# A change to a kernel

A Trainium2 kernel in raw Bass. Each change is traced through the code before it is run; then its result is given, and at the end why.

## The inputs

From the reference program:

~~~python
D_MODEL = 1024
BATCH = 1
SEQ = 512
DEPTH = 2
GRID_W = 64
CTX_LEN = 256
EPS = 1e-6
ADA_SCALE = 0.5
HEAD_DIM = 128
BLOCK = 128
A_Q_HEADS = 8
A_KV_HEADS = 2
A_REP = A_Q_HEADS // A_KV_HEADS
WINDOW = 128
B_Q_HEADS = 8
B_KV_HEADS = 2
B_REP = B_Q_HEADS // B_KV_HEADS
ROPE_THETA = 10000.0
A_Q = A_Q_HEADS * HEAD_DIM
A_KV = A_KV_HEADS * HEAD_DIM
B_Q = B_Q_HEADS * HEAD_DIM
B_KV = B_KV_HEADS * HEAD_DIM
ATTN_SPLITS = [A_Q, A_KV, A_KV, A_Q, B_Q, B_KV, B_KV, B_Q]
ATTN_IN = sum(ATTN_SPLITS)
ATTN_WIDTH = A_Q + B_Q
D_INNER = 2 * D_MODEL
SSM_HEAD_DIM = 64
SSM_HEADS = D_INNER // SSM_HEAD_DIM
SSM_GROUPS = 8
D_STATE = 128
D_CONV = 3
SSM_CHUNK = 128
CONV_DIM = D_INNER + 2 * SSM_GROUPS * D_STATE
SSM_SPLITS = [D_INNER, CONV_DIM, 2 * SSM_HEADS]
SSM_IN = sum(SSM_SPLITS)
kernel_name = "hybrid_ctx_prefix_attn_ssd_backbone"
_drawn_inputs = setup_inputs
def setup_inputs(seed: int = 0) -> dict:
    key = jax.random.key(seed)
    ks = jax.random.split(key, 24)
    na = (DEPTH + 1) // 2
    ns = DEPTH // 2
    nrm = lambda k, shape, scale: jax.random.normal(k, shape, jnp.float32) * scale
    dt0 = jnp.exp(jax.random.uniform(ks[16], (ns, 2, SSM_HEADS), jnp.float32, math.log(1e-3), math.log(1e-1)))
    return {
        "x": nrm(ks[0], (BATCH, SEQ, D_MODEL), 1.0),
        "c": nrm(ks[1], (BATCH, D_MODEL), 1.0),
        "ctx": nrm(ks[2], (BATCH, CTX_LEN, D_MODEL), 1.0),
        "c_ctx": nrm(ks[3], (D_MODEL,), 1.0),
        "w_ada": nrm(ks[4], (DEPTH, D_MODEL, 3 * D_MODEL), ADA_SCALE * D_MODEL ** -0.5),
        "b_ada": nrm(ks[5], (DEPTH, 3 * D_MODEL), 0.01),
        "norm_pre": 1.0 + nrm(ks[6], (DEPTH, D_MODEL), 0.05),
        "norm_post": 1.0 + nrm(ks[7], (DEPTH, D_MODEL), 0.05),
        "attn_w_in": nrm(ks[8], (na, D_MODEL, ATTN_IN), D_MODEL ** -0.5),
        "attn_w_out": nrm(ks[9], (na, ATTN_WIDTH, D_MODEL), ATTN_WIDTH ** -0.5),
        "attn_sink": nrm(ks[10], (na, A_Q_HEADS), 0.5),
        "attn_q_norm": 1.0 + nrm(ks[11], (na, HEAD_DIM), 0.05),
        "attn_k_norm": 1.0 + nrm(ks[12], (na, HEAD_DIM), 0.05),
        "ssm_w_in": nrm(ks[13], (ns, D_MODEL, SSM_IN), D_MODEL ** -0.5),
        "ssm_conv_w": nrm(ks[14], (ns, D_CONV, CONV_DIM), D_CONV ** -0.5),
        "ssm_conv_b": nrm(ks[15], (ns, CONV_DIM), 0.01),
        "ssm_dt_bias": dt0 + jnp.log(-jnp.expm1(-dt0)),
        "ssm_a_log": jnp.log(jax.random.uniform(ks[17], (ns, 2, SSM_HEADS), jnp.float32, 1.0, 16.0)),
        "ssm_d": 1.0 + nrm(ks[18], (ns, SSM_HEADS), 0.1),
        "ssm_norm": 1.0 + nrm(ks[19], (ns, D_INNER), 0.05),
        "ssm_w_out": nrm(ks[20], (ns, D_INNER, D_MODEL), D_INNER ** -0.5),
    }
def setup_inputs(seed=0):
    import zlib
    import numpy as np
    out = dict(_drawn_inputs(seed))
    spreads = {}
    factors = {'b_ada': 2.812,
     'norm_post': 2.793,
     'attn_sink': 8.0,
     'attn_q_norm': 8.0,
     'attn_k_norm': 8.0,
     'ssm_conv_b': 8.0,
     'ssm_d': 4.044,
     'ssm_norm': 4.054}
    for name, (base, spread) in spreads.items():
        noise = np.random.default_rng([zlib.crc32(name.encode()), seed]).standard_normal(out[name].shape)
        drawn = base * np.exp(spread * noise) if base else spread * noise
        out[name] = __import__('jax').numpy.asarray(drawn.astype(out[name].dtype))
    for name, factor in factors.items():
        out[name] = (out[name] * factor).astype(out[name].dtype)
    return out
~~~

## The kernel

This version passes the check below. Parts that the changes do not touch are left out, as marked.

~~~python
import concourse.bass as bass
from concourse import mybir
from contextlib import ExitStack
P = 128
D_MODEL, SEQ, CTX = 1024, 512, 256
TOK = CTX + SEQ
TT = TOK // P
CT = CTX // P
KT = D_MODEL // P
EPS = 1e-6
HEADS = 16
GROUPS = 4
SCALE = P ** -0.5
NR = 4
ADA = 3 * KT
ADA_EARLY = 2 * KT
MASKED = -float(2 ** 100)
SSM_GROUPS = 8
# ... lines 19 to 24 left out
def column_places():
    at, where = 0, {}
    for name, n in (("b_ada", 2 * ADA), ("pre", 2 * KT), ("post", 2 * KT), ("conv_w", 3 * 32), ("conv_b", 32),
                    ("ssm_norm", 16), ("q_norm", 1), ("k_norm", 1)):
        where[name] = (at, at + n)
        at += n
    return where, at
# ... lines 32 to 38 left out
def build(nc, io):
    f32, f32r = mybir.dt.float32, mybir.dt.float32r
    ALU, ACT, AX = mybir.AluOpType, mybir.ActivationFunctionType, mybir.AxisListType
    PE_, V_, A_, G_ = nc.tensor, nc.vector, nc.scalar, nc.gpsimd
    ds = bass.ds
    keep = ExitStack()
    def sbuf(stack, name, shape, dt=f32):
        return stack.enter_context(nc.sbuf_tensor(name, shape, dt))
    def psum(name, shape):
        return keep.enter_context(nc.psum_tensor(name, shape, f32))
    def sem(name):
        return keep.enter_context(nc.semaphore(name))
    def f(ap):
        return ap.bitcast(f32)
    wraw = sbuf(keep, "wraw", [P, NR, KT, P])
# ... lines 54 to 62 stand in the diff
    mod = sbuf(keep, "mod", [P, 2 * ADA, 2])
    gain = sbuf(keep, "gain", [P, 2, KT, 2])
    ssq = sbuf(keep, "ssq", [P, 4, 8])
    vvar = sbuf(keep, "vvar", [P, 4, 8])
    rstd = sbuf(keep, "rstd", [P, 4, 8])
    half = sbuf(keep, "half", [P, 8])
    nothing = sbuf(keep, "nothing", [P, 1])
    gcolx = sbuf(keep, "gcolx", [P, 2, KT, 2])
    psL = [psum("psL0", [P, 512]), psum("psL1", [P, 512])]
    psC = psum("psC", [P, 512])
    psS = psum("psS", [P, 1024])
    psT = psum("psT", [P, 1024])
# ... lines 75 to 86 stand in the diff
        costab = sbuf(s, "costab", [P, SEQ])
        sintab = sbuf(s, "sintab", [P, SEQ])
        maskr = sbuf(s, "maskr", [P, 2, P], f32r)
        Khi = sbuf(s, "Khi", [P, GROUPS, TOK], f32r)
        Klo = sbuf(s, "Klo", [P, GROUPS, TOK], f32r)
# ... lines 92 to 114 left out
    ph.close()
    ph = ExitStack()
    X1 = sbuf(ph, "X1", [P, TT, D_MODEL])
    with ExitStack() as s:
        Yhi = sbuf(s, "Yhi", [P, HEADS, TOK], f32r)
        Ylo = sbuf(s, "Ylo", [P, HEADS, TOK], f32r)
        Yraw = sbuf(s, "Yraw", [P, 2, TOK])
        Yo = sbuf(s, "Yo", [P, TT, D_MODEL])
        grow = sbuf(s, "grow", [P, 2, D_MODEL])
        dg = sbuf(s, "dg", [P, KT, P])
        junk1 = sbuf(s, "junk1", [P, 512])
    h1hi = sbuf(ph, "h1hi", [P, KT, TOK], f32r)
    h1lo = sbuf(ph, "h1lo", [P, KT, TOK], f32r)
    with ExitStack() as s:
        XN = sbuf(s, "XN", [P, TT, D_MODEL])
        HS1 = sbuf(s, "HS1", [P, 2, TOK])
        junk2 = sbuf(s, "junk2", [P, D_MODEL])
# ... lines 132 to 134 left out
    at = 0
    for name, n in (("U", 3 * TOK + SEQ), ("sz", LT * GW), ("E", DIRS * GH * P), ("y1", 2 * GW), ("y2", GW),
                    ("y3", GW), ("yg", GW)):
        places[name] = x1flat[:, at:at + n]
        at += n
# ... lines 140 to 183 left out
    ph.close()
    ph = ExitStack()
    X2 = sbuf(ph, "X2", [P, TT, D_MODEL])
    with ExitStack() as s:
        Y1hi = sbuf(s, "Y1hi", [P, HEADS, SEQ], f32r)
        Y1lo = sbuf(s, "Y1lo", [P, HEADS, SEQ], f32r)
        Y1raw = sbuf(s, "Y1raw", [P, 2, SEQ])
        Yo1 = sbuf(s, "Yo1", [P, LT, D_MODEL])
        grow1 = sbuf(s, "grow1", [P, D_MODEL])
        junk3 = sbuf(s, "junk3", [P, 512])
        dg1 = sbuf(s, "dg1", [P, KT, P])
    s_small = sem("small_loaded")
    s_x = [sem(f"x_loaded{t}") for t in range(TT)]
    s_w = [sem(f"raw_weights_loaded{i}") for i in range(NR)]
    s_const = sem("constants_made")
    s_whi, s_wlo, s_wused = sem("weight_hi"), sem("weight_lo"), sem("weight_used")
    s_ada = sem("modulation_tile_done")
    s_c = sem("silu_c_step")
# ... lines 202 to 228 left out
    NW_KV = 2 * GROUPS
    W_HEAD0 = NW_KV
    W_OUT0 = NW_KV + 2 * HEADS
    USES_ADA = ADA_EARLY // NR
    USES_HEAD0 = USES_ADA + NW_KV // NR
    USES_OUT0 = USES_HEAD0 + HEADS
    LATE_PER = 2 * GROUPS
# ... lines 236 to 238 left out
    W_OUT1 = W_SSM + 4 + 6 * SSM_GROUPS - 4
    USES_SSM = USES_OUT0 + 2 * KT // NR
    TRI_STEPS = 11
    Q_OUT1 = W_OUT1 - W_SSM
    USES_OUT1 = USES_SSM + Q_OUT1 // 3
    BLOCKS = TT
    PAIRS = TT // 2
    SLOTS = GROUPS * BLOCKS
    LATEC = TOK
    def col(name, i=0, n=1):
        a = COLS[name][0] + i
        return cols[:, a:a + n]
    s_x1s = sem("x1_stored")
    s_dt, s_dtp, s_rows1, s_tri = sem("dt_step"), sem("dt_projected"), sem("rows_loaded"), sem("triangles")
    s_aa, s_cum = sem("a_split"), sem("running_sums")
    s_pc, s_pl = sem("tile_ctx_projected"), sem("tile_lat_projected")
    s_cmc, s_cml = sem("conv_mid_ctx"), sem("conv_mid_lat")
# ... lines 256 to 280 left out
        return gtap[:, j, i:i + 1]
    def ssm_w(q):
        return W_SSM + q
    def bcast2(ap, n):
        return ap.unsqueeze(2).broadcast_to([P, n, 2])
# ... lines 286 to 299 stand in the diff
        sp.dma_start(sintab[:], io["sin"]).then_inc(s_tab, 16)
# ... lines 301 to 307 stand in the diff
        def head_loads(j, first):
            for c in range(2):
                sp.wait_ge(s_wlo, 5 + c if first else W_HEAD0 + 2 * (j - 1) + c + 1)
                sp.dma_start(wraw[:, c], io["w_in"][NW_KV + 2 * j + c]).then_inc(s_w[c], 16)
            for c in range(2):
# ... lines 313 to 319 stand in the diff
            sp.wait_ge(s_yst, 16 * j + STORED)
            sp.dma_start(io["y_spill"][j], Yst[:, par, :]).then_inc(s_yst, 16)
        head_loads(0, True)
        head_loads(1, False)
        with sp.Fori(0, (HEADS - 2) // 2) as i:
            for e in range(2):
                head_loads(2 * i + 2 + e, False)
                y_store(2 * i + e, e)
        for c in range(NR):
# ... lines 329 to 335 stand in the diff
        y_store(HEADS - 1, 1)
        sp.wait_ge(s_pv, 3 * HEADS)
        sp.wait_ge(s_y, 3 * HEADS)
        for t in range(TT):
            sp.dma_start(X1[:, t, :], io["xc"][t]).then_inc(s_xr, 16)
        for c in range(NR, 2 * KT):
            sp.wait_ge(s_wlo, W_OUT0 + c - NR + 1)
            sp.dma_start(wraw[:, c % NR], io["w_out0"][c]).then_inc(s_w[c % NR], 16)
        sp.wait_ge(s_wlo, W_OUT0 + 2 * KT)
        sp.dma_start(wraw[:, NR - 1, :, 0:2 * SSM_HEADS], io["w_dt"]).then_inc(s_w[NR - 1], 16)
        def tile_load(q, q3):
            sp.wait_ge(s_wlo, W_SSM + q - 2 if not (isinstance(q, int) and q < 3) else W_OUT0 + 2 * KT - 3 + q)
            sp.dma_start(wraw[:, q3], io["w_ssm"][q]).then_inc(s_w[q3], 16)
# ... lines 349 to 351 left out
        for t in range(LT):
            sp.dma_start(io["x1_spill"][t], X1[:, CT + t, :]).then_inc(s_x1s, 16)
        tile_load(2, 2)
        sp.wait_ge(s_hl, KT + KT)
        sp.dma_start(rows1[:], io["rows"][8:NROWS].partition_broadcast(P)).then_inc(s_rows1, 16)
# ... lines 357 to 360 left out
        def y1_store(g):
            sp.wait_ge(s_yte, LT * (g + 1))
            sp.wait_ge(s_y1st, 16 * g + 16)
            sp.dma_start(io["y1_spill"][g], YT[:]).then_inc(s_y1st, 16)
# ... lines 365 to 370 left out
        def out1_load(c):
            if c < NR - 1:
                sp.wait_ge(s_wlo, W_OUT1 - 2 + c)
            elif c == NR - 1:
                sp.wait_ge(s_wlo, W_DT + 1)
            else:
                sp.wait_ge(s_wlo, W_OUT1 + c - NR + 1)
            sp.dma_start(wraw[:, c % NR], io["w_out1"][c]).then_inc(s_w[c % NR], 16)
        for c in range(NR):
# ... lines 380 to 382 left out
        for t in range(LT):
            sp.dma_start(X2[:, t, :], io["x1_spill"][t]).then_inc(s_x2, 16)
        for c in range(NR, 2 * KT):
            out1_load(c)
        for t in range(LT):
            sp.wait_ge(s_res, 2 * TT + 2 * t + 2)
            sp.dma_start(io["out"][t], X2[:, t, :]).then_inc(s_out, 16)
# ... lines 390 to 398 left out
    def due(s, light, heavy):
        for hs in range(GROUPS):
            if s == hs * BLOCKS + (heavy if hs == GROUPS - 1 else light):
# ... lines 402 to 415 left out
    def free_hi_lo(eng, w, par, tile):
        if isinstance(w, int) and w < 2:
            return
        if isinstance(w, int) and W_DT + 2 > w >= W_OUT0 + 2:
# ... lines 420 to 422 left out
    @block.scalar
    def _(act):
        def weight_hi(tile, par, slot, use):
            w = 2 * tile + par
# ... lines 427 to 434 stand in the diff
                act.wait_ge(s_ssq, t)
            A_.activation(junk0[:], X0[:, t, :], ACT.Square, accum_out=ssq[:, 0, t:t + 1]).then_inc(s_ssq, 1)
        act.wait_ge(s_rstd, 1)
        for t in range(TT):
            A_.activation(X0[:, t, :], X0[:, t, :], ACT.Copy, scale=rstd[:, 0, t:t + 1]).then_inc(s_xn, 1)
        act.wait_ge(s_gain, 1)
        for k in range(KT):
# ... lines 442 to 444 left out
            ps = (psS, psT)[k % 2]
            A_.activation(HS0[:, k % 2, 0:CTX], ps[:, 0:CTX], ACT.Identity, bias=mod[:, k, 1:2],
                          scale=gain[:, 0, k, 1:2])
            A_.activation(HS0[:, k % 2, CTX:TOK], ps[:, CTX:TOK], ACT.Identity, bias=mod[:, k, 0:1],
                          scale=gain[:, 0, k, 0:1]).then_inc(s_hs, 1)
        def q_ctx(e, norm, scale):
            act.wait_ge(s_qc, e + 1)
            if not (isinstance(e, int) and e == 0):
# ... lines 453 to 455 left out
            A_.activation(QR[:, 0:CTX], psC[:, 0:CTX], ACT.Identity, scale=scale).then_inc(s_qcev, 1)
        def q_lat(e, norm, scale):
# ... lines 458 to 460 left out
            A_.activation(QR[:, CTX:TOK], psL[0][:, :], ACT.Identity, scale=scale).then_inc(s_qlev, 1)
# ... lines 462 to 464 left out
        def gate_ctx(e):
            act.wait_ge(s_gc, e + 1)
            A_.activation(TH[:, 0:CTX], psC[:, 0:CTX], ACT.Tanh, scale=0.5).then_inc(s_thc, 1)
        def gate_lat(e):
            act.wait_ge(s_gl, e + 1)
            A_.activation(TH[:, CTX:TOK], psL[1][:, :], ACT.Tanh, scale=0.5).then_inc(s_thl, 1)
        act.wait_ge(s_hl, KT)
        for w in range(2):
            weight_hi(0, w, w, USES_ADA + 1)
        for g in range(GROUPS):
            norm = g >= 2
# ... lines 476 to 489 stand in the diff
            if norm:
                act.wait_ge(s_kn, g - 1)
            else:
                act.wait_ge(s_rope, g + 1)
# ... lines 494 to 499 left out
        for c in range(2):
            weight_hi(W_HEAD0 // 2 + 1, c, c, USES_HEAD0 + 2)
        def attention(r, last):
            for s in range(SLOTS + 3):
                n = SLOTS * r + s
                if (hs := due(s, 6, 8)) is not None and not (last and hs == GROUPS - 1):
                    gate_lat(GROUPS + GROUPS * r + hs + 1)
                if s < SLOTS:
                    hs, b = s // BLOCKS, s % BLOCKS
# ... lines 509 to 513 left out
                    A_.activation(PR[:, s % 2, a:TOK], psS[:, a:TOK], ACT.Exp, bias=nmax[:, s % 2:s % 2 + 1],
                                  scale=SCALE if banded else rq[:, hs % 2, b:b + 1],
                                  accum_out=esum[:, s % 2:s % 2 + 1]).then_inc(s_ex, 1)
# ... lines 517 to 519 left out
                if 1 <= s <= SLOTS:
                    pb = (s - 1) % BLOCKS
                    lo, hi, a = window(pb, (s - 1) // BLOCKS < 2)
# ... lines 523 to 525 left out
                    A_.activation(PThi[:, a // P:TT, (pb % 2) * P:(pb % 2 + 1) * P],
                                  psT[:, a:TOK].rearrange("p (t q) -> p t q", q=P), ACT.Copy).then_inc(s_pth, 1)
# ... lines 528 to 533 left out
                if (hs := due(s, 4, 5)) is not None and not (last and hs == GROUPS - 1):
                    gate_ctx(GROUPS + GROUPS * r + hs + 1)
                    q_hi(GROUPS + GROUPS * r + hs + 1, (hs + 1) % 2)
                    weight_hi(W_HEAD0 // 2 + GROUPS * r + hs + 2, 0, 0, USES_HEAD0 + GROUPS * r + hs + 3)
                if (hs := due(s, 7, 8)) is not None and not (last and hs == GROUPS - 1):
                    weight_hi(W_HEAD0 // 2 + GROUPS * r + hs + 2, 1, 1, USES_HEAD0 + GROUPS * r + hs + 3)
        with act.Fori(0, HEADS // GROUPS - 1) as r:
            attention(r, False)
        attention(HEADS // GROUPS - 1, True)
        def y_load(k):
# ... lines 544 to 546 left out
            act.dma_start(Yraw[:, k % 2, :], io["y_spill"][k]).then_inc(s_yld[k % 2], 16)
        act.wait_ge(s_y, PAIRS * HEADS)
        act.wait_ge(s_yst, 16 * HEADS + STORED)
        y_load(0)
        y_load(1)
        for nh in range(2):
            for c in range(KT):
                w = W_OUT0 + nh * KT + c
                if w >= W_OUT0 + 2:
                    weight_hi(w // 2, w % 2, (w - W_OUT0) % NR, USES_OUT0 + (w - W_OUT0) // NR + 1)
# ... lines 557 to 562 left out
                if nh == 0 and c in (5, 7):
                    v = (c - 5) // 2
                    act.wait_ge(s_gr4, KT * (v + 1))
                    A_.activation(grow[:, v, :], psT[:, :], ACT.Copy).then_inc(s_gre, 1)
            for t in range(TT):
# ... lines 568 to 570 left out
                A_.activation(junk1[:], Yo[:, t, nh * 512:(nh + 1) * 512], ACT.Square, accum_out=ssq[:, 1 + nh, t:t + 1]).then_inc(s_sq2, 1)
        for t in range(TT):
# ... lines 573 to 575 left out
            A_.activation(junk2[:], X1[:, t, :], ACT.Square, accum_out=ssq[:, 0, t:t + 1]).then_inc(s_ssq, 1)
        act.wait_ge(s_rstd, 3)
        act.wait_ge(s_gain, 2)
        for t in range(TT):
            A_.activation(XN[:, t, :], X1[:, t, :], ACT.Copy, scale=rstd[:, 2, t:t + 1]).then_inc(s_xn, 1)
        for k in range(KT):
# ... lines 582 to 585 left out
            A_.activation(HS1[:, k % 2, 0:CTX], ps[:, 0:CTX], ACT.Identity, bias=mod[:, ADA + k, 1:2],
                          scale=gain[:, 1, k, 1:2])
            A_.activation(HS1[:, k % 2, CTX:TOK], ps[:, CTX:TOK], ACT.Identity, bias=mod[:, ADA + k, 0:1],
                          scale=gain[:, 1, k, 0:1]).then_inc(s_hs, 1)
        H2_ = 2 * SSM_HEADS
        def ssm_hi(q, q3, q2):
            act.wait_ge(s_w[q3], 16 * (USES_SSM + 1) + 16 * q)
            A_.activation(whi[:, q2], wraw[:, q3], ACT.Copy).then_inc(s_whi, 1)
        act.wait_ge(s_w[NR - 1], 16 * (USES_SSM + 1))
        out_chunk_done(act, 2 * KT - 2)
        A_.activation(whi[:, 0, :, 0:H2_], wraw[:, NR - 1, :, 0:H2_], ACT.Copy).then_inc(s_whi, 1)
# ... lines 597 to 618 left out
        def conv_ctx(g, i):
            act.wait_ge(s_pc, 3 * g + i + 1)
            A_.activation(U[i][:, 0:CTX], psC[:, 0:CTX], ACT.Identity, bias=tap(3, i),
                          scale=tap(1, i)).then_inc(s_cmc, 1)
        def conv_lat(g, i):
            act.wait_ge(s_pl, 4 * g + i + 1)
            A_.activation(lat(U[i], i), psL[i % 2][:, :], ACT.Identity, bias=tap(3, i),
                          scale=tap(1, i)).then_inc(s_cml, 1)
        def conv_tanh(g, i, first=False):
# ... lines 628 to 631 left out
            A_.activation(CTH[:, 0:SEQ if i == 3 else TOK], U[i], ACT.Tanh).then_inc(s_cth, 1)
# ... lines 633 to 646 left out
        def squares(g, c):
            act.wait_ge(s_yg, LT * g + c + 1)
            A_.activation(y1[:, 0:GW], yg, ACT.Square, accum_out=yss[:, 0:1]).then_inc(s_yq, 1)
        def y_norm(g, c):
            act.wait_ge(s_yr, LT * g + c + 1)
            A_.activation(ynm[:], yg, ACT.Copy, scale=yrs[:, 0:1]).then_inc(s_yn, 1)
        def y_out(g, c):
# ... lines 654 to 657 left out
            for i in range(2):
                last = A_.activation(YT[:, i, c * P:(c + 1) * P], psV[:, i * P:(i + 1) * P], ACT.Copy,
                                     scale=gnorm[:, i:i + 1])
# ... lines 661 to 670 left out
        def ssd(g, last):
# ... lines 672 to 685 left out
            A_.activation(thz[:], psS[:, :], ACT.Tanh, scale=0.5).then_inc(s_tz, 1)
            if not last:
                ssm_hi(2 * g + 2, 1, 0)
            else:
                for c in range(2):
                    act.wait_ge(s_w[c], 16 * (USES_OUT1 + 1))
                    A_.activation(whi[:, (W_OUT1 + c) % 2], wraw[:, c], ACT.Copy).then_inc(s_whi, 1)
# ... lines 693 to 742 left out
        def y1_load(k):
            if k >= 2:
                act.wait_ge(s_yl, HEADS + k - 1)
            act.wait_ge(s_y1st, 16 * (k // 2 + 1) + 16)
            act.dma_start(Y1raw[:, k % 2, :], io["y1_spill"][k // 2, :, k % 2, :]).then_inc(s_y1ld[k % 2], 16)
# ... lines 748 to 750 left out
        for nh in range(2):
            for c in range(KT):
                i = nh * KT + c
                if i >= 2:
                    act.wait_ge(s_w[i % NR], 16 * ((USES_OUT1 if i % NR < 3 else USES_SSM + 1) + i // NR + 1))
                    out1_chunk_done(act, i - 2)
                    A_.activation(whi[:, (W_OUT1 + i) % 2], wraw[:, i % NR], ACT.Copy).then_inc(s_whi, 1)
                if nh == 0:
                    for k in (2 * c, 2 * c + 1):
                        act.wait_ge(s_y1ld[k % 2], 16 * (k // 2 + 1))
                        A_.activation(Y1hi[:, k, :], Y1raw[:, k % 2, :], ACT.Copy).then_inc(s_yh, 1)
                        if 1 <= k < HEADS - 1:
                            y1_load(k + 1)
                if nh == 0 and c == 5:
                    act.wait_ge(s_gr1, KT)
                    A_.activation(grow1[:], psT[:, :], ACT.Copy).then_inc(s_gre1, 1)
            for t in range(LT):
                act.wait_ge(s_yo, 2 * TT + nh * LT + t + 1)
                if nh or t:
                    act.wait_ge(s_sq2, 2 * TT + nh * LT + t)
                A_.activation(junk3[:], Yo1[:, t, nh * 512:(nh + 1) * 512], ACT.Square,
                              accum_out=ssq[:, 1 + nh, t:t + 1]).then_inc(s_sq2, 1)
# ... lines 773 to 785 stand in the diff
                                ALU.add, ALU.mult).then_inc(s_gain, 1)
        for k in range(KT):
            dve.wait_ge(s_hs, k + 1)
            V_.tensor_copy(hhi[:, k, :], HS0[:, k % 2, :]).then_inc(s_hh, 1)
            dve.wait_ge(s_hh, k + 1)
            V_.tensor_tensor(hlo[:, k, :], HS0[:, k % 2, :], f(hhi[:, k, :]), ALU.subtract).then_inc(s_hl, 1)
        H2 = P // 2
        def rope(e):
# ... lines 794 to 800 left out
            V_.tensor_tensor(x, T1[:], T2[:], ALU.add).then_inc(s_rope, 1)
        def variance(u, factor=1.0):
            dve.wait_ge(s_nq, u + 1)
            V_.tensor_scalar(vq[:], psV[:, 0:TT], factor / P, factor * EPS, ALU.mult,
                             ALU.add).then_inc(s_vq, 1)
        def gate(e, par, part):
            if part == 0:
                dve.wait_ge(s_thc, e + 1)
                V_.scalar_tensor_tensor(SG[:, par, 0:CTX], TH[:, 0:CTX], 1.0, psC[:, 0:CTX], ALU.add,
                                        ALU.mult).then_inc(s_sgc, 1)
            else:
                dve.wait_ge(s_thl, e + 1)
                V_.scalar_tensor_tensor(SG[:, par, CTX:TOK], TH[:, CTX:TOK], 1.0, psL[1][:, :], ALU.add,
# ... lines 814 to 816 left out
        for g in range(GROUPS):
# ... lines 818 to 826 left out
            V_.tensor_tensor(Vlo[:, :, vals], psT[:, 0:TOK].rearrange("p (t d) -> p t d", t=TT),
                             f(Vhi[:, :, vals]), ALU.subtract).then_inc(s_vlo, 1)
            if g >= 2:
                dve.wait_ge(s_rkb, g - 1)
                dve.wait_ge(s_rope, g + 1)
                V_.tensor_tensor(QR[:], QR[:], psT[:, 0:TOK], ALU.mult).then_inc(s_kn, 1)
# ... lines 833 to 837 left out
        def attention(r, last):
            for s in range(SLOTS + 3):
                n = SLOTS * r + s
# ... lines 841 to 846 left out
                if s < SLOTS:
                    hs, b = s // BLOCKS, s % BLOCKS
# ... lines 849 to 861 left out
                if s < SLOTS:
                    hs, b = s // BLOCKS, s % BLOCKS
                    if hs < 2:
                        dve.wait_ge(s_es, 2 * BLOCKS * r + s + 1)
                        dve.wait_ge(s_ex, n + 1)
                        V_.tensor_tensor(eall[:, p], esum[:, p], esink[:, p], ALU.add).then_inc(s_ea, 1)
                        dve.wait_ge(s_ea, 2 * BLOCKS * r + s + 1)
                        V_.reciprocal(rinv[:, p], eall[:, p]).then_inc(s_ri, 1)
                    else:
                        dve.wait_ge(s_ex, n + 1)
                        V_.reciprocal(rinv[:, p], esum[:, p]).then_inc(s_ri, 1)
# ... lines 873 to 878 stand in the diff
                    pb = (s - 1) % BLOCKS
                    lo, hi, a = window(pb, (s - 1) // BLOCKS < 2)
                    q = slice((pb % 2) * P, (pb % 2 + 1) * P)
                    dve.wait_ge(s_pth, n)
                    V_.tensor_tensor(PTlo[:, a // P:TT, q], psT[:, a:TOK].rearrange("p (t q) -> p t q", q=P),
                                     f(PThi[:, a // P:TT, q]), ALU.subtract).then_inc(s_ptl, 1)
                if s >= 3 and s % 2:
                    pair = (s - 3) // 2
                    hs, q = pair // PAIRS, pair % PAIRS
                    dve.wait_ge(s_pv, PAIRS * GROUPS * r + pair + 1)
                    if q == 0:
                        dve.wait_ge(s_yst, 16 * (GROUPS * r + hs + 1))
                    V_.tensor_tensor(Yst[:, hs % 2, q * 2 * P:(q + 1) * 2 * P], psV[:, 0:2 * P],
                                     SG[:, hs % 2, q * 2 * P:(q + 1) * 2 * P], ALU.mult).then_inc(s_y, 1)
# ... lines 893 to 901 stand in the diff
            attention(r, False)
        attention(HEADS // GROUPS - 1, True)
        def gate_columns(layer):
            V_.tensor_tensor(gcolx[:, layer], mod[:, layer * ADA + 2 * KT:layer * ADA + 3 * KT, :],
                             bcast2(col("post", layer * KT, KT), KT), ALU.mult).then_inc(s_gate, 1)
# ... lines 907 to 913 left out
        dve.wait_ge(s_adal, HEADS // GROUPS)
        gate_columns(0)
        dve.wait_ge(s_gate, 1)
        for k in range(HEADS):
# ... lines 918 to 926 left out
        V_.tensor_tensor(ssq[:, 3, 0:TT], ssq[:, 1, 0:TT], ssq[:, 2, 0:TT], ALU.add).then_inc(s_var, 1)
        dve.wait_ge(s_var, 2)
        V_.tensor_scalar(vvar[:, 1, 0:TT], ssq[:, 3, 0:TT], 1.0 / D_MODEL, EPS, ALU.mult, ALU.add).then_inc(s_var, 1)
# ... lines 930 to 932 left out
        for t in range(TT):
# ... lines 934 to 938 left out
            V_.tensor_tensor(X1[:, t, :], X1[:, t, :], Yo[:, t, :], ALU.add).then_inc(s_res, 1)
        dve.wait_ge(s_ssq, TT + TT)
        V_.tensor_scalar(vvar[:, 2, 0:TT], ssq[:, 0, 0:TT], 1.0 / D_MODEL, EPS, ALU.mult, ALU.add).then_inc(s_var, 1)
        V_.scalar_tensor_tensor(gain[:, 1], mod[:, ADA + KT:ADA + 2 * KT, :], 1.0, bcast2(col("pre", KT, KT), KT),
                                ALU.add, ALU.mult).then_inc(s_gain, 1)
# ... lines 944 to 958 left out
        V_.tensor_tensor(dt_x, psL[0][:, 0:TT * H2_].rearrange("p (t h) -> p t h", t=TT), rows_b(rows1[:, H2_:2 * H2_]),
                         ALU.add).then_inc(s_dt, 1)
# ... lines 961 to 963 left out
        V_.tensor_scalar(dt_u, dt_e, 1.0, None, ALU.add).then_inc(s_dt, 1)
        dve.wait_ge(s_dt, 5)
        V_.scalar_tensor_tensor(dt_e, dt_u, -1.0, dt_e, ALU.add, ALU.subtract).then_inc(s_ny, 1)
# ... lines 967 to 972 left out
        V_.scalar_tensor_tensor(dt_x, dt_x, 0.0, dt_l, ALU.max, ALU.add).then_inc(s_ny, 1)
# ... lines 974 to 991 left out
        def outer_taps(g, i, u, ps, n, mid, step, done, k):
            dve.wait_ge(mid, k + 1)
            V_.scalar_tensor_tensor(u[:, 1:n], ps[:, 0:n - 1], tap(0, i), u[:, 1:n], ALU.mult, ALU.add).then_inc(step, 1)
            dve.wait_ge(step, k + 1)
            V_.scalar_tensor_tensor(u[:, 0:n - 1], ps[:, 1:n], tap(2, i), u[:, 0:n - 1], ALU.mult,
                                    ALU.add).then_inc(done, 1)
# ... lines 998 to 1001 left out
        def silu(g, i):
            dve.wait_ge(s_cth, 4 * g + i + 1)
            V_.scalar_tensor_tensor(U[i], CTH[:, 0:SEQ if i == 3 else TOK], 1.0, U[i], ALU.add, ALU.mult).then_inc(s_u, 1)
        def group_taps(g):
            at = convh[:].rearrange("p (j b g) -> p j b g", j=4, b=4)
            V_.tensor_copy(gtap[:, :, 0:2], convh[:].rearrange("p (j b) -> p j b", j=4)[:, :, ds(2 * g, 2)])
            V_.tensor_copy(gtap[:, :, 2:4], at[:, :, 2:4, ds(g, 1)].rearrange("p j b g -> p j (b g)")).then_inc(s_nh, 1)
# ... lines 1009 to 1015 left out
        def variance1(g, c):
            dve.wait_ge(s_yq, LT * g + c + 1)
            V_.tensor_scalar(yvv[:, 0:1], yss[:, 0:1], 0.25 / GW, EPS, ALU.mult, ALU.add).then_inc(s_yv, 1)
# ... lines 1019 to 1023 left out
        def ssd(g, last):
# ... lines 1025 to 1034 left out
            V_.tensor_tensor(btlo[:], psT[:, 0:TOK].rearrange("p (t d) -> p t d", t=TT), f(bthi[:]), ALU.subtract).then_inc(s_btl, 1)
# ... lines 1036 to 1038 left out
            V_.scalar_tensor_tensor(sz, thz[:], 1.0, psS[:, :], ALU.add, ALU.mult).then_inc(s_sz, 1)
            dve.wait_ge(s_gp, g + 1)
            for i in range(STEPS):
# ... lines 1042 to 1057 left out
                else:
                    if i > 1:
                        dve.wait_ge(s_Hl, LT * g + i - 1)
                    V_.tensor_tensor(hcur[:], hdec[:], ybank[0], ALU.add).then_inc(s_hc, 1)
# ... lines 1062 to 1064 left out
            for c in range(LT):
                n = LT * g + c
                dve.wait_ge(s_ed, n + 1)
                V_.tensor_tensor(Wm[:], E[:, 0:GH * P], E[:, GH * P:2 * GH * P], ALU.add).then_inc(s_wm, 1)
# ... lines 1069 to 1082 left out
                V_.tensor_tensor(y2, ybank[1][:, P:P + GW], xD[:], ALU.add).then_inc(s_y2, 1)
# ... lines 1084 to 1087 left out
                V_.tensor_tensor(y3, y1[:, 0:GW], y1[:, GW:2 * GW], ALU.add).then_inc(s_y3, 1)
                dve.wait_ge(s_y3, n + 1)
                V_.tensor_tensor(y2, y2, y3, ALU.add).then_inc(s_yy, 1)
# ... lines 1091 to 1101 left out
        for k in range(HEADS):
            dve.wait_ge(s_yh, HEADS + k + 1)
# ... lines 1104 to 1112 left out
        V_.tensor_tensor(ssq[:, 3, 0:LT], ssq[:, 1, 0:LT], ssq[:, 2, 0:LT], ALU.add).then_inc(s_var, 1)
        dve.wait_ge(s_var, 5)
        V_.tensor_scalar(vvar[:, 3, 0:LT], ssq[:, 3, 0:LT], 1.0 / D_MODEL, EPS, ALU.mult, ALU.add).then_inc(s_var, 1)
# ... lines 1116 to 1119 left out
        for t in range(LT):
# ... lines 1121 to 1123 left out
            V_.tensor_tensor(X2[:, t, :], X2[:, t, :], Yo1[:, t, :], ALU.add).then_inc(s_res, 1)
    @block.gpsimd
    def _(pool):
# ... lines 1127 to 1137 left out
        def weight_lo(w, par, slot):
            pool.wait_ge(s_whi, w + 1)
            G_.tensor_tensor(wlo[:, par], wraw[:, slot], f(whi[:, par]), ALU.subtract).then_inc(s_wlo, 1)
# ... lines 1141 to 1274 left out
        for c in range(2, 2 * KT):
            weight_lo(W_OUT1 + c, (W_OUT1 + c) % 2, c % NR)
        pool.wait_ge(s_var, 6)
        inv_sqrt(rstd[:, 3, 0:LT], vvar[:, 3, 0:LT], LT, s_rstd)
    @block.tensor
    def _(pe):
        def mm3(out, a_hi, a_lo, b_hi, b_lo, start, stop):
# ... lines 1282 to 1296 stand in the diff
            ps = (psS, psT)[k % 2]
            if k >= 2:
                pe.wait_ge(s_hs, k - 1)
            for t in range(TT):
                last = PE_.transpose(ps[:, t * P:(t + 1) * P], X0[:, t, k * P:(k + 1) * P], ident[:])
            last.then_inc(s_xt, 1)
        def project(e, kind, part, k0, k1, w, done):
# ... lines 1304 to 1306 left out
            for i in range(k0, k1):
# ... lines 1308 to 1310 left out
                last = PE_.matmul(out, a, b, start=i == 0, stop=i == 3 * KT - 1, skip_group_check=True)
                if i == 3 * KT - 1:
                    last.then_inc(done, 1)
        def ctx_bank_free(e, kind):
            if kind == 0:
                if isinstance(e, int) and e <= GROUPS:
# ... lines 1317 to 1322 left out
        def lat_bank_free(e, kind):
            if kind == 0:
                if not (isinstance(e, int) and e == 0):
                    pe.wait_ge(s_qlev, e)
            elif isinstance(e, int) and e <= GROUPS:
# ... lines 1328 to 1340 left out
        def square_sums(u, e, pairs=None):
            pe.wait_ge(s_qlev, e + 1)
            if not (isinstance(u, int) and u == 0):
# ... lines 1344 to 1346 left out
            for t in range(TT):
                last = PE_.matmul(psV[:, t:t + 1], SQ[:, t * P:(t + 1) * P], ones[:, 0:1],
                                  start=True, stop=True, skip_group_check=True)
            last.then_inc(s_nq, 1)
        def finish_kv(g):
# ... lines 1352 to 1358 left out
            for t in range(TT):
                last = PE_.transpose(psT[:, t * P:(t + 1) * P], TH[:, t * P:(t + 1) * P], ident[:])
            last.then_inc(s_vt, 1)
            if g >= 2:
                pe.wait_ge(s_dgk, g - 1)
                pe.wait_ge(s_vlo, g + 1)
                for t in range(TT):
                    last = PE_.matmul(psT[:, t * P:(t + 1) * P], ones[:], dgk[:, t, :], start=True, stop=True,
                                      skip_group_check=True)
# ... lines 1368 to 1374 left out
        def scores(r, s):
            n = SLOTS * r + s
            hs, b = s // BLOCKS, s % BLOCKS
# ... lines 1378 to 1384 left out
            if hi > lo:
# ... lines 1386 to 1388 left out
                if banded and i >= 1:
                    PE_.matmul(psS[:, a:a + P], identr[:], maskr[:, 0, :], start=False, stop=i == LT - 1,
                               skip_group_check=True)
                if banded and i < LT - 1:
                    PE_.matmul(psS[:, SEQ - P:SEQ], identr[:], maskr[:, 1, :], start=False, stop=True,
                               skip_group_check=True)
            mm3(psS[:, SEQ:TOK], qh, ql, Khi[:, hs, 0:CTX], Klo[:, hs, 0:CTX], True, True).then_inc(s_sc, 1)
        def transposes(r, s):
            n = SLOTS * r + s
            lo, hi, a = window(s % BLOCKS, s // BLOCKS < 2)
# ... lines 1399 to 1409 stand in the diff
        def values(r, pair):
            hs, q = pair // PAIRS, pair % PAIRS
            p = PAIRS * GROUPS * r + pair
            pe.wait_ge(s_ptl, 2 * p + 2)
# ... lines 1414 to 1418 left out
            if q:
                b = 2 * q
                (lo0, hi0, a0), (lo1, hi1, a1) = window(b, hs < 2), window(b + 1, hs < 2)
                slot = lambda kt, lo, a: a // P + kt - lo
                for kt in range(min(lo0, lo1), max(hi0, hi1)):
                    in0, in1 = lo0 <= kt < hi0, lo1 <= kt < hi1
                    if in0 and in1 and slot(kt, lo0, a0) == slot(kt, lo1, a1):
                        todo.append((CT + kt, slot(kt, lo0, a0), 0, 2))
                    else:
                        if in0:
                            todo.append((CT + kt, slot(kt, lo0, a0), 0, 1))
                        if in1:
                            todo.append((CT + kt, slot(kt, lo1, a1), 1, 2))
            for i, (kt, sl, x0, x1) in enumerate(todo):
                x = slice(x0 * P, x1 * P)
                last = mm3(psV[:, x0 * P:x1 * P], Vhi[:, kt, hs * P:(hs + 1) * P],
# ... lines 1435 to 1437 left out
        def next_part(r, s, h, last):
            hs = min(s // BLOCKS, GROUPS - 1)
# ... lines 1440 to 1442 left out
            at = 2 * (s - hs * BLOCKS) + h
            if hs < GROUPS - 1:
                i0, i1 = 8 * at, 8 * at + 8
            else:
                i0, i1 = (6 * at, 6 * at + 6) if at < 12 else (72 + 12 * ((at - 12) // 2), 72 + 12 * ((at - 12) // 2) + 12)
                if at >= 12 and h == 1:
                    return
            kind, part, i0 = i0 // 48, i0 // 24 % 2, i0 % 24
            i1 = i0 + (8 if hs < GROUPS - 1 else 6 if at < 12 else 12)
# ... lines 1452 to 1457 left out
        def attention(r, last):
            for s in range(SLOTS + 2):
                hs, b = s // BLOCKS, s % BLOCKS
                if s < SLOTS:
                    scores(r, s)
                if s >= 3 and s % 2 and s < SLOTS:
                    values(r, (s - 3) // 2)
                next_part(r, s, 0, last)
                if 1 <= s <= SLOTS:
# ... lines 1467 to 1470 left out
                if s == SLOTS + 1:
                    values(r, PAIRS * GROUPS - 1)
        with pe.Fori(0, HEADS // GROUPS - 1) as r:
            attention(r, False)
        attention(HEADS // GROUPS - 1, True)
        for nh in range(2):
            for c in range(KT):
                w = W_OUT0 + nh * KT + c
                tile_ready(w)
                for kk in range(2):
# ... lines 1481 to 1485 left out
                    for t in range(TT):
                        if k == 0:
                            if nh == 0 and t == 0:
                                pe.wait_ge(s_y, PAIRS * HEADS)
                                pe.wait_ge(s_ptl, BLOCKS * HEADS)
# ... lines 1491 to 1532 left out
        PE_.matmul(psS[:, 0:TT * H2_], onesr[:], ahi[:].rearrange("p t h -> p (t h)"), start=True, stop=False,
                   skip_group_check=True)
        PE_.matmul(psS[:, 0:TT * H2_], onesr[:], alo[:].rearrange("p t h -> p (t h)"), start=False, stop=True,
                   skip_group_check=True).then_inc(s_cum, 1)
# ... lines 1537 to 1563 left out
        def ssd(g, last_group):
# ... lines 1565 to 1572 left out
            def z(half, cs):
                for c in cs:
                    q = slice((CT + c) * P, (CT + c + 1) * P)
                    for kk in range(KT // 2):
                        k = half * KT // 2 + kk
                        slot = (1, 0)[half]
# ... lines 1579 to 1669 left out
        for nh in range(2):
            for c in range(KT):
                i = nh * KT + c
                tile_ready(W_OUT1 + i)
                for kk in range(2):
# ... lines 1675 to 1678 left out
                    if nh == 0:
                        pe.wait_ge(s_yl, HEADS + k + 1)
                    for t in range(LT):
# ... lines 1682 to 1684 left out
                        last = mm3(tok_bank[t], Y1hi[:, k, q], Y1lo[:, k, q], wh, wl, k == 0, k == HEADS - 1)
                        if k == HEADS - 1:
# ... lines 1687 to 1689 left out
                if nh == 0 and c == 4:
                    for k in range(KT):
                        pe.wait_ge(s_dg1, k + 1)
                        PE_.matmul(psT[:, k * P:(k + 1) * P], ones[:], dg1[:, k, :], start=True, stop=True,
                                   skip_group_check=True).then_inc(s_gr1, 1)
def kernel(**inputs):
    import numpy as np
    import concourse.bacc as bacc
    from concourse.bass_utils import run_bass_kernel_spmd as run
    a = {k: np.asarray(v) for k, v in inputs.items()}
    f32 = mybir.dt.float32
    def tiles(w, columns):
        w = w[:, columns].reshape(KT, P, -1, P)
        return np.ascontiguousarray(w.transpose(2, 1, 0, 3))
    def colvec(v):
        return v.reshape(-1, P).T
    def out_chunks(w):
        w = w.reshape(-1, 2, P, 2, 512)
        return np.ascontiguousarray(w.transpose(3, 0, 2, 1, 4).reshape(-1, P, KT, P))
    split = np.concatenate([np.arange(0, P, 2), np.arange(1, P, 2)])
    off = dict(zip(("qa", "ka", "va", "ga", "qb", "kb", "vb", "gb"), (0, 1024, 1280, 1536, 2560, 3584, 3840, 4096)))
    order, rows_out, sinks = [], [], []
    for g in range(GROUPS):
        t = "ab"[g // 2]
        order += [off["k" + t] + (g % 2) * P + split, off["v" + t] + (g % 2) * P + np.arange(P)]
    for r in range(HEADS // GROUPS):
        for g in range(GROUPS):
            t, h = "ab"[g // 2], (g % 2) * GROUPS + r
            order += [off["q" + t] + h * P + split, off["g" + t] + h * P + np.arange(P)]
            rows_out.append((g // 2) * 1024 + h * P + np.arange(P))
            if g < 2:
                sinks.append(h)
    order, rows_out = np.concatenate(order), np.concatenate(rows_out)
    inv = 1.0 / (np.float32(10000.0) ** (np.arange(32, dtype=np.float32) / np.float32(32)))
    row = np.repeat(np.arange(SEQ // 64), 64).astype(np.float32)
    colp = np.tile(np.arange(64), SEQ // 64).astype(np.float32)
    ang = np.concatenate([row[:, None] * inv, colp[:, None] * inv], -1).astype(np.float32).T
    cos, sin = np.cos(ang).astype(np.float32), np.sin(ang).astype(np.float32)
    cw = a["ssm_conv_w"][0]
    columns = [colvec(a["b_ada"].reshape(-1)), colvec(a["norm_pre"].reshape(-1)), colvec(a["norm_post"].reshape(-1)),
               colvec(cw.reshape(-1)), colvec(a["ssm_conv_b"][0]), colvec(a["ssm_norm"][0]),
               a["attn_q_norm"][0][split][:, None], a["attn_k_norm"][0][split][:, None]]
    wi = a["ssm_w_in"][0]
    ssm = []
    for g in range(SSM_GROUPS):
        x = [tiles(wi, 2048 + 256 * g + np.arange(256)), tiles(wi, 4096 + P * g + np.arange(P)),
# ... lines 1736 to 1745 stand in the diff
        "w_ada": ada[0][None, :ADA_EARLY],
        "w_ada_late": np.concatenate([ada[0][ADA_EARLY:], ada[1]]),
        "w_in": tiles(a["attn_w_in"][0], order),
        "w_out0": out_chunks(a["attn_w_out"][0][rows_out]),
        "w_ssm": np.concatenate(ssm),
        "w_dt": wi[:, 6144:6208].reshape(KT, P, 64).transpose(1, 0, 2),
        "w_out1": out_chunks(a["ssm_w_out"][0]),
        "cos": np.concatenate([cos, cos]), "sin": np.concatenate([sin, -sin]),
    }
    arrays = {"in_" + k: np.ascontiguousarray(v) for k, v in arrays.items()}
    nc = bacc.Bacc("TRN2", target_bir_lowering=False, num_devices=1)
    io = {k[3:]: nc.dram_tensor(k, v.shape, f32, kind="ExternalInput").ap() for k, v in arrays.items()}
    io["out"] = nc.dram_tensor("out", (LT, P, D_MODEL), f32, kind="ExternalOutput").ap()
    io["y_spill"] = nc.dram_tensor("y_spill", (HEADS, P, TOK), f32, kind="Internal").ap()
    io["x1_spill"] = nc.dram_tensor("x1_spill", (LT, P, D_MODEL), f32, kind="Internal").ap()
    io["y1_spill"] = nc.dram_tensor("y1_spill", (SSM_GROUPS, P, 2, SEQ), f32, kind="Internal").ap()
    build(nc, io)
    r = run(nc, [arrays], core_ids=[0])
    return r.results[0]["out"].reshape(1, SEQ, D_MODEL)
~~~

## The check

Each version is built for the chip and then run in the instruction-level simulator with its race detector on. The run must end, and the outputs must be finite and agree with the reference within bounds. A version can fail by a data race, a semaphore race, a deadlock, NaN or inf, wrong values, a read of memory that it has not written, or a refusal by the build. The simulator fills memory that was never written with NaN and refuses most reads of bytes that still belong to an earlier tile.

## Change 1, to the kernel above

~~~diff
--- before.py
+++ after.py
@@ -54,9 +54,6 @@
     whi = sbuf(keep, "whi", [P, 2, KT, P], f32r)
     wlo = sbuf(keep, "wlo", [P, 2, KT, P], f32r)
     cols = sbuf(keep, "cols", [P, NCOLS])
-    cvec = sbuf(keep, "cvec", [P, KT, 2])
-    cth = sbuf(keep, "cth", [P, KT, 2])
-    csilu = sbuf(keep, "csilu", [P, KT, 2])
     ident = sbuf(keep, "ident", [P, P])
     identr = sbuf(keep, "identr", [P, P], f32r)
     ones = sbuf(keep, "ones", [P, P])
@@ -75,12 +72,16 @@
     psV = psum("psV", [P, 512])
     tok_bank = [psL[0][:, :], psL[1][:, :], psC[:, :], psS[:, 0:512], psS[:, 512:1024], psV[:, :]]
     ph = ExitStack()
+    csilu = sbuf(ph, "csilu", [P, 2, D_MODEL])
+    product = sbuf(ph, "product", [P, D_MODEL])
+    modp = sbuf(ph, "modp", [P, ADA_EARLY, 2])
     hhi = sbuf(ph, "hhi", [P, KT, TOK], f32r)
     hlo = sbuf(ph, "hlo", [P, KT, TOK], f32r)
     with ExitStack() as s:
         X0 = sbuf(s, "X0", [P, TT, D_MODEL])
         HS0 = sbuf(s, "HS0", [P, 2, TOK])
         junk0 = sbuf(s, "junk0", [P, D_MODEL])
+        cth = sbuf(s, "cth", [P, 2, D_MODEL])
     with ExitStack() as s:
         rowt = sbuf(s, "rowt", [P, 8])
         nsink = sbuf(s, "nsink", [P, 8])
@@ -286,14 +287,15 @@
     block = keep.enter_context(nc.Block())
     @block.sync
     def _(sp):
-        sp.dma_start(cvec[:], io["cvec"]).then_inc(s_small, 16)
+        for v in range(2):
+            sp.dma_start(csilu[:, v], io["cvec"][v].partition_broadcast(P)).then_inc(s_small, 16)
         sp.dma_start(cols[:], io["cols"]).then_inc(s_small, 16)
         for t in range(NR):
             sp.dma_start(wraw[:, t], io["w_ada"][0, t]).then_inc(s_w[t], 16)
         for t in range(TT):
             sp.dma_start(X0[:, t, :], io["xc"][t]).then_inc(s_x[t], 16)
         for t in range(NR, ADA_EARLY):
-            sp.wait_ge(s_ada, t - NR + 1)
+            sp.wait_ge(s_ada, 2 * (t - NR + 1))
             sp.dma_start(wraw[:, t % NR], io["w_ada"][0, t]).then_inc(s_w[t % NR], 16)
         sp.wait_ge(s_hl, KT)
         sp.dma_start(costab[:], io["cos"]).then_inc(s_tab, 16)
@@ -301,7 +303,7 @@
         sp.dma_start(rowt[:], io["rows"][ROWS["sink"][0]:ROWS["sink"][1]].partition_broadcast(P)).then_inc(s_tab, 16)
         for u in range(NW_KV):
             if u < NR:
-                sp.wait_ge(s_ada, ADA_EARLY - NR + u + 1)
+                sp.wait_ge(s_ada, 2 * (ADA_EARLY - NR + u + 1))
             else:
                 sp.wait_ge(s_wlo, u - NR + 1)
             sp.dma_start(wraw[:, u % NR], io["w_in"][u]).then_inc(s_w[u % NR], 16)
@@ -313,7 +315,7 @@
                 if first:
                     sp.wait_ge(s_wlo, 7 + c)
                 else:
-                    sp.wait_ge(s_ada, ADA_EARLY + 2 * (j - 1) + c + 1)
+                    sp.wait_ge(s_ada, 2 * (ADA_EARLY + 2 * (j - 1) + c + 1))
                 sp.dma_start(wraw[:, 2 + c], io["w_ada_late"][2 * j + c]).then_inc(s_w[2 + c], 16)
         def y_store(j, par):
             sp.wait_ge(s_y, 3 * j + 3)
@@ -329,7 +331,7 @@
             if c < 2:
                 sp.wait_ge(s_wlo, W_OUT0 - 2 + c + 1)
             else:
-                sp.wait_ge(s_ada, ADA_EARLY + 2 * HEADS - 2 + c - 1)
+                sp.wait_ge(s_ada, 2 * (ADA_EARLY + 2 * HEADS - 2 + c - 1))
             sp.dma_start(wraw[:, c], io["w_out0"][c]).then_inc(s_w[c], 16)
             if c == 1:
                 y_store(HEADS - 2, 0)
@@ -427,8 +429,8 @@
             act.wait_ge(s_w[slot], 16 * use)
             free_hi_lo(act, w, par, tile)
             A_.activation(whi[:, par], wraw[:, slot], ACT.Copy).then_inc(s_whi, 1)
-        act.wait_ge(s_small, 32)
-        A_.activation(cth[:], cvec[:], ACT.Tanh, scale=0.5).then_inc(s_c, 1)
+        act.wait_ge(s_small, 48)
+        A_.activation(cth[:], csilu[:], ACT.Tanh, scale=0.5).then_inc(s_c, 1)
         for t in range(TT):
             act.wait_ge(s_x[t], 16)
             if t:
@@ -476,14 +478,14 @@
             scale = col("k_norm") if norm else 1.0
             q_ctx(g, norm, scale)
             q_lat(g, norm, scale)
+            weight_hi(g + 1, 0, (2 * g + 2) % NR, USES_ADA + (2 * g + 2) // NR + 1)
             act.wait_ge(s_gc, g + 1)
             if g:
                 act.wait_ge(s_vt, g)
             A_.activation(TH[:, 0:CTX], psC[:, 0:CTX], ACT.Copy).then_inc(s_thc, 1)
             act.wait_ge(s_gl, g + 1)
             A_.activation(TH[:, CTX:TOK], psL[1][:, :], ACT.Copy).then_inc(s_thl, 1)
-            for w in (2 * g + 2, 2 * g + 3):
-                weight_hi(w // 2, w % 2, w % NR, USES_ADA + w // NR + 1)
+            weight_hi(g + 1, 1, (2 * g + 3) % NR, USES_ADA + (2 * g + 3) // NR + 1)
             act.wait_ge(s_vt, g + 1)
             A_.activation(Vhi[:, :, g * P:(g + 1) * P], psT[:, 0:TOK].rearrange("p (t d) -> p t d", t=TT),
                           ACT.Copy).then_inc(s_vhi, 1)
@@ -773,13 +775,22 @@
     @block.vector
     def _(dve):
         dve.wait_ge(s_c, 1)
-        V_.scalar_tensor_tensor(csilu[:], cth[:], 1.0, cvec[:], ALU.add, ALU.mult).then_inc(s_c, 1)
+        V_.scalar_tensor_tensor(csilu[:], cth[:], 1.0, csilu[:], ALU.add, ALU.mult).then_inc(s_c, 1)
+        def modulation(n, v, slot, tile):
+            if not (isinstance(n, int) and n == 0):
+                dve.wait_ge(s_ada, n)
+            V_.tensor_tensor_reduce(out=product[:], in0=wraw[:, slot].rearrange("p a b -> p (a b)"),
+                                    in1=csilu[:, v, :], scale=0.5, scalar=0.0, op0=ALU.mult, op1=ALU.add,
+                                    accum_out=modp[:, tile, v:v + 1]).then_inc(s_ada, 1)
         dve.wait_ge(s_c, 2)
-        V_.tensor_scalar(csilu[:], csilu[:], 0.5, None, ALU.mult).then_inc(s_c, 1)
+        for t in range(ADA_EARLY):
+            dve.wait_ge(s_w[t % NR], 16 * (t // NR + 1))
+            for v in range(2):
+                modulation(2 * t + v, v, t % NR, t)
         dve.wait_ge(s_ssq, TT)
         V_.tensor_scalar(vvar[:, 0, 0:TT], ssq[:, 0, 0:TT], 1.0 / D_MODEL, EPS, ALU.mult, ALU.add).then_inc(s_var, 1)
-        dve.wait_ge(s_ada, ADA_EARLY)
-        V_.tensor_tensor(mod[:, 0:ADA_EARLY, :], psV[:, 0:2 * ADA_EARLY].rearrange("p (t v) -> p t v", v=2),
+        dve.wait_ge(s_ada, 2 * ADA_EARLY)
+        V_.tensor_tensor(mod[:, 0:ADA_EARLY, :], modp[:],
                          bcast2(col("b_ada", 0, ADA_EARLY), ADA_EARLY), ALU.add).then_inc(s_mod, 1)
         dve.wait_ge(s_mod, 1)
         V_.scalar_tensor_tensor(gain[:, 0], mod[:, KT:2 * KT, :], 1.0, bcast2(col("pre", 0, KT), KT),
@@ -873,6 +884,11 @@
                     dve.wait_ge(s_ri, n + 1)
                     V_.tensor_scalar(PR[:, s % 2, a:TOK], PR[:, s % 2, a:TOK], rinv[:, p], 0.5, ALU.mult,
                                      ALU.mult).then_inc(s_pn, 1)
+                if s < SLOTS and s % BLOCKS not in (0, 3):
+                    hs, i = s // BLOCKS, (0, 0, 1, 0, 2, 3)[s % BLOCKS]
+                    if i % 2 == 0:
+                        dve.wait_ge(s_w[2 + i // 2], 16 * (USES_HEAD0 + 1) + 16 * (GROUPS * r + hs))
+                    modulation(2 * ADA_EARLY + 2 * LATE_PER * r + 4 * hs + i, i % 2, 2 + i // 2, 2 * hs + i // 2)
                 if not skip(hs := due(s, 4, 5)):
                     rope(tile(hs))
                 if 1 <= s <= SLOTS:
@@ -893,9 +909,9 @@
                 if not skip(hs := due(s, 4, 5)) and (hs + 1) % GROUPS >= 2:
                     variance(2 * r + hs + 1, P)
                 if s == SLOTS + 1:
-                    dve.wait_ge(s_ada, ADA_EARLY + LATE_PER * (r + 1))
+                    dve.wait_ge(s_ada, 2 * ADA_EARLY + 2 * LATE_PER * (r + 1))
                     V_.tensor_tensor(mod[:, ds(LATE_PER * r + ADA_EARLY, LATE_PER), :],
-                                     psT[:, LATEC:LATEC + 2 * LATE_PER].rearrange("p (t v) -> p t v", v=2),
+                                     modp[:, 0:LATE_PER, :],
                                      bcast2(cols[:, ds(LATE_PER * r + ADA_EARLY + COLS["b_ada"][0], LATE_PER)], LATE_PER),
                                      ALU.add).then_inc(s_adal, 1)
         with dve.Fori(0, HEADS // GROUPS - 1) as r:
@@ -1282,15 +1298,6 @@
             PE_.matmul(out, a_hi, b_hi, start=start, stop=False, skip_group_check=True)
             PE_.matmul(out, a_hi, b_lo, start=False, stop=False, skip_group_check=True)
             return PE_.matmul(out, a_lo, b_hi, start=False, stop=stop, skip_group_check=True)
-        def modulation(slot, out):
-            for k in range(KT):
-                last = PE_.matmul(out, wraw[:, slot, k, :], csilu[:, k, :], start=k == 0, stop=k == KT - 1,
-                                  skip_group_check=True)
-            last.then_inc(s_ada, 1)
-        pe.wait_ge(s_c, 3)
-        for t in range(ADA_EARLY):
-            pe.wait_ge(s_w[t % NR], 16 * (t // NR + 1))
-            modulation(t % NR, psV[:, 2 * t:2 * t + 2])
         pe.wait_ge(s_const, 4)
         pe.wait_ge(s_xn, TT)
         for k in range(KT):
@@ -1399,11 +1406,6 @@
             pe.wait_ge(s_pn, n + 1)
             if s:
                 pe.wait_ge(s_ptl, n)
-            if s % BLOCKS in (0, 3):
-                c = s % BLOCKS // 3
-                pe.wait_ge(s_w[2 + c], 16 * (USES_HEAD0 + 1) + 16 * (GROUPS * r + s // BLOCKS))
-                at = LATEC + 2 * (2 * (s // BLOCKS) + c)
-                modulation(2 + c, psT[:, at:at + 2])
             for t in range(a // P, TT):
                 last = PE_.transpose(psT[:, t * P:(t + 1) * P], PR[:, s % 2, t * P:(t + 1) * P], ident[:])
             last.then_inc(s_pt, 1)
@@ -1736,10 +1738,10 @@
              tiles(wi, 5120 + P * g + np.arange(P))]
         z = wi[:, 256 * g:256 * g + 256].reshape(2, 4, P, 256).transpose(0, 2, 1, 3).reshape(2, P, KT, P)
         ssm += x + [z]
-    ada = [tiles(a["w_ada"][l], np.arange(3 * D_MODEL)) for l in range(2)]
+    ada = [a["w_ada"][l].T.reshape(-1, P, KT, P) for l in range(2)]
     arrays = {
         "xc": np.concatenate([a["ctx"][0], a["x"][0]]).reshape(TT, P, D_MODEL),
-        "cvec": np.stack([colvec(a["c"][0]), colvec(a["c_ctx"])], -1),
+        "cvec": np.stack([a["c"][0], a["c_ctx"]]),
         "cols": np.concatenate(columns, 1),
         "rows": np.concatenate([a["attn_sink"][0][sinks], a["ssm_a_log"][0].reshape(-1),
                                 a["ssm_dt_bias"][0].reshape(-1), a["ssm_d"][0]]),
~~~

### Trace

1. Hunks, in order.
 - Allocation: `cvec`, `cth`, `csilu` (64 B per partition each) leave `keep`. `csilu` (8192 B), `product` (4096 B), `modp` (128 B) become the first tensors of `ph`; `cth` (8192 B) joins the first inner stack.
 - SP start: two broadcast loads of `csilu`, then `cols`, all on `s_small`.
 - SP: waits on `s_ada` doubled at the early loads, `w_in`, the late loads and `w_out0`.
 - ACT: waits for `s_small` 48, and tanh reads `csilu`.
 - ACT: the even `weight_hi` moves ahead of the V evacuation.
 - DVE: in-place silu; `modulation` by `tensor_tensor_reduce` into `modp`; `mod` reads `modp` instead of `psV`.
 - DVE attention: one late modulation in four of six steps, and the closing add reads `modp` instead of `psT`.
 - PE: the modulation matmuls and their `s_c`, `s_w` waits go.
 - Host: layouts of `w_ada` and `cvec`.

2. Space. `ph` grows by 12416 B while `keep` loses 192 B. The attention scratch of lines 92 to 114 is left out, so no total can be formed and no finding follows.

3. Layout and values. `a["w_ada"][l].T` is 3072 by 1024. Reshaped to (24, 128, 8, 128), tile t at partition p holds output column 128t+p, and its 1024 free elements are the contraction index. `csilu[:, v, :]` holds the same 1024 values on every partition. The product sum times 0.5 is the old halved silu dot product. `modp[:, tile, v]` matches `mod[:, tile, v]`. The values agree.

4. Operands. `wraw` and `csilu` are fp32 SBUF tensors over 128 partitions with 1024 elements each, starting in the same quadrant, and `product` has the same extent. The Trainium skill's quadrant hazard does not apply. Nothing here touches PSUM.

5. Start. The three SP loads give 48, and ACT waits for 48, so both `csilu` and `cols` have landed. `s_c` becomes 1 after tanh and 2 after the in-place product; DVE waits for 2 before modulating. The removed PE wait for 3 went with its increment. Other waiters on `s_small` may stand in omitted lines; they cannot be judged.

6. Early trips. t=0 runs n=0 and n=1, taking `s_ada` to 2; SP reloads slot 0 with tile 4 at `2 * (4 - 4 + 1)` = 2. At t=7, n=14 and 15 give 16, and tile 11 waits for 16. The last pair gives 32. `w_in` tiles u=0 to 3 wait for 26, 28, 30 and 32. Each `product` rewrite waits for the previous modulation. `mod` waits for 32. These close.

7. Could the moved `weight_hi` deadlock? At g=0 it needs tile 2 in slot 2, loaded once `s_ada` is 30. At g=3 it needs w=8 in slot 0, which `head_loads(0, True)` loads after `s_wlo` 5. Tile 4 itself reaches `s_wlo` 5 earlier. The K tile of the same parity has been projected before `q_lat`. No printed wait points forwards; the body of `free_hi_lo` is partly left out.

8. Late trips. In r=0, steps 1, 2, 4, 5 map to i=0, 1, 2, 3, giving n=32 to 35 and `modp` tiles 0 and 1. In head slot 3 the last is n=47, tile 7. In r=3 the last is n=32+48+12+3=95, so `s_ada` ends at 96. The late load for j=1 waits for 34 and 36, matching the slots just consumed. SP's `w_out0` loads for c=2 and 3 wait for 94 and 96. `wraw` reuse and the final `csilu` and `product` accesses are therefore ordered before the later SP commands.

9. Reuse of `modp` between rounds: the first early overwrite is behind `dve.wait_ge(s_mod, 1)`. Between rounds, the closing add reads `modp`, then the next round's modulation writes it on the same DVE queue with no explicit wait on `s_adal`. This is a read followed by a write on one strict-FIFO engine; the Trainium skill does not say whether such a pair is safe without a wait. It is left open and the verdict does not need it.

10. The inner-stack `cth`: its last read is the silu at `s_c` 2, and DVE's waits for that precede the chain to `s_hl` 8. SP waits `s_hl` at KT before loading the tables, which lie on `X0`'s bytes and not on `cth`'s. Closed for those loads.

11. Who takes the bytes of the new `ph` tensors after `ph.close()`? The new `ph` begins with `X1`, 24576 B, at the place where `csilu` began. With offsets from that base, `csilu` is 0 to 8191, `product` 8192 to 12287, `modp` 12288 to 12415. `X1[:, 3, :]` is 12288 to 16383, so it covers all of `modp`.
 Its writer is SP's `sp.dma_start(X1[:, t, :], io["xc"][t])`. The waits before it are `s_pv` at 48 and `s_y` at 48, plus `y_store(HEADS - 1, 1)`, which adds `s_y` 48 and completion of earlier stores, and the earlier `s_ada` 96.

12. Is the last reader of `modp` finished by then? In DVE's `attention(3, True)` at s=25, the branch `if s >= 3 and s % 2` handles pair 11 and issues the `Yst` product whose `.then_inc(s_y, 1)` makes 48. Only afterwards comes `if s == SLOTS + 1`, waiting for `s_ada` 96 and reading `modp[:, 0:LATE_PER, :]`, with `.then_inc(s_adal, 1)`. That read signals only `s_adal`.
 SP waits on no `s_adal` between there and the `X1` loads; the whole stretch from the `w_out0` loop is printed. `s_ada` 96 marks completion of the modulation that wrote `modp`, not of the add. `s_y` 48 marks an instruction ahead of the add. DVE's own later `dve.wait_ge(s_adal, HEADS // GROUPS)` orders only DVE.
 The DMA write of `X1[:, 3, :]` and the DVE read of `modp` are unordered. The old code read PSUM `psT` here, which no SBUF load could overwrite.

13. Does PSUM change elsewhere? Removal of the modulation columns only takes writes away from `psV` and `psT`; the replacement reads SBUF. No new bank conflict appears.

14. Weighing. Counts, values and early waits hold. The determined fault is the step 12 pair: the last round's `mod` add reads `modp` while SP may load token tile 3 of `X1` over it. DMA latency may let the add win in time, but nothing enforces it, and the race detector judges ordering. Unformed SBUF space and omitted `s_small` waits are lesser risks. The forecast is a data race at the handover from the attention phase to `X1`.

Verdict before the run: it fails with a data race (chance of passing: 8 in 100).

### Result

The version deadlocked.

~~~text
DeadlockException: Deadlock detected!
simulate(): machine quiescent with 12 timeline(s) still parked — deadlock:
  Core 0: DVE waits for ACT, ACT waits for SP, SP waits for DVE.
  The program has branches, so an instruction said to be still to come may never run.
  Core 0: DVE is stuck at I-2359 (EventSemaphore, just before kernel.py:878): sink_exp (Sem147) is 5 and must be >= 6. ACT I-653 (Activation, kernel.py:520) adds 1 on each pass of its loop, and ACT is stuck in that loop at I-713; 23 more instructions would add to it.
  Core 0: ACT is stuck at I-713 (EventSemaphore, just before kernel.py:431): raw_weights_loaded0 (Sem107) is 128 and must be >= 144. SP I-149 (DMACopy, kernel.py:313) would add 16, but comes 5 instructions after I-124, where SP is stuck; 15 more instructions would add to it.
  Core 0: SP is stuck at I-124 (DMACopy, kernel.py:319): modulation_tile_done (Sem115) is 35 and must be >= 36. DVE I-9474 (ISA, kernel.py:782) adds 1 on each pass of its loop, and DVE is stuck in that loop at I-2359; 31 more instructions would add to it.
  Core 0: PL is stuck at I-3947 (TensorTensor, kernel.py:1156): weight_hi
~~~

## Trying a fix

DVE stands at step 5 of round 0, waiting for `s_es` 6. ACT stands in step 4's `weight_hi`, whose use 9 asks `s_w[0]` for 144; it has 128. SP issues that load in `head_loads(2)`, but stands in `head_loads(1)`, where `s_ada` is 35 and must be 36. The 36th increment is i=3, which the change's tuple puts in DVE step 5, behind ACT's step 5. The removed PE code consumed both late tiles by PE's step 4. A repair must finish all four modulations no later than DVE's step 4, before `rope`; the run shows DVE passes that point. Steps 1 to 4 do so in every head slot. Separately, step 12's open pair on `modp` needs SP to wait for `s_adal` 4 before loading `X1`.

~~~diff
--- before.py
+++ after.py
@@ -339,4 +339,5 @@
         sp.wait_ge(s_pv, 3 * HEADS)
         sp.wait_ge(s_y, 3 * HEADS)
+        sp.wait_ge(s_adal, HEADS // GROUPS)
         for t in range(TT):
             sp.dma_start(X1[:, t, :], io["xc"][t]).then_inc(s_xr, 16)
@@ -885,6 +886,6 @@
                     V_.tensor_scalar(PR[:, s % 2, a:TOK], PR[:, s % 2, a:TOK], rinv[:, p], 0.5, ALU.mult,
                                      ALU.mult).then_inc(s_pn, 1)
-                if s < SLOTS and s % BLOCKS not in (0, 3):
-                    hs, i = s // BLOCKS, (0, 0, 1, 0, 2, 3)[s % BLOCKS]
+                if s < SLOTS and s % BLOCKS not in (0, 5):
+                    hs, i = s // BLOCKS, s % BLOCKS - 1
                     if i % 2 == 0:
                         dve.wait_ge(s_w[2 + i // 2], 16 * (USES_HEAD0 + 1) + 16 * (GROUPS * r + hs))
~~~

DVE now raises `s_ada` to 36 in step 4 without needing ACT's stalled `weight_hi`, so SP reaches the load that makes 144. Later slots repeat this, and the order of n stays 32 to 95. The `s_adal` wait needs only DVE's closing add, which needs nothing SP issues later. Remaining risk: the shifted `ph` layout gives `Yraw`, `Yo` or `dg` other bytes of left-out scratch, and that handover has not yet been run. Passing is more likely than not. Chance of passing: 75 in 100.

The patched version passed the check.

The run bears out the step order and shows no fault in the shifted `ph` layout; the patched version was not run on a chip. It cures the cycle, but no run tested the `s_adal` wait alone. That wait gives up overlap of the `X1` loads with the closing add; `modp` in `keep` would avoid it. The claim that a repair must finish by step 4, "before `rope`", is too strict. The run shows DVE getting as far as the `s_es` wait in step 5, so step 4 after `rope`, or step 5 ahead of that wait, would serve. In head slot 3, where ACT's `weight_hi` comes one step later, the printed lines also allow step 5 where change 1 had it.

## Why change 1 failed

The rule comes from the code and the message: each queue stops at its unmet wait, so an increment placed behind such a wait cannot release it. A chip would hang too; the Trainium skill names unsatisfiable semaphore waits as a cause of hangs.

Before the change PE did both modulations of a late tile in `transposes`, for blocks 0 and 3, behind `s_pn`, `s_ptl` and the tile's own `s_w` wait. None of them needed ACT to be past its step-4 `weight_hi`.

The trace in hindsight. Step 8 fell short. It matched each n to its SP target correctly, then stopped at the slot being consumed and never asked what DVE needs to reach s=5. Step 7 tested `weight_hi` for deadlock only in the key/value phase.

The ACT instruction that raises `s_es` stands in omitted lines, so the message is what places it. The same block also has `dve.wait_ge(s_ex, n + 1)`, and ACT's step-5 `Exp` that meets it is printed. That wait, ACT's `due(s, 4, 5)` call of `weight_hi` with slot 0, and the SP order inside `head_loads` would have shown the cycle.

The race in step 12 holds on the printed lines, but the run stopped in round 0, before that handover. Step 14 ranked it first only because the cycle was missed. The patched version orders the pair with the `s_adal` wait.

To carry over. When work that signals a buffer release moves to another engine's queue, place each increment in that queue's step order. Then check that the step's own waits do not depend on an engine waiting for a load queued behind that release.
